# Modulated block with state-space mixers, gated feed-forward and layer norms

A Trainium2 kernel in Tile, and a series of changes to it. Each change is traced through the code, then its result is given.

`gemv_in` multiplies `sc` by streamed weights into the PSUM tile `pg`; VectorE turns the result into scale and shift for the input, which is stored as high and low F32R parts in `XL` and the context tiles. `first_mm` splits the `w1` weights the same way and accumulates six PSUM banks `pA` over eight `kp` trips, after which `chan`, the `w3` loop and the later projections fill further banks. Between these steps `pump` advances the generator `side_gen`, which issues the other mixers on its own "side" banks as its credit allows. The framework derives the waits from tile accesses, passes a tag's slot on when the earlier tile has had its last access, and orders accesses to one bank of a tile as the code writes them. `chained` adds build-time edges that keep its products in code order.

## The inputs

The reference program's inputs, by name, type and shape:

~~~text
x: float32 [1, 256, 2048]
c: float32 [1, 2048]
ctx: float32 [1, 256, 2048]
c_ctx: float32 [2048]
w_ada: float32 [1, 2048, 12288]
b_ada: float32 [1, 12288]
w_in: float32 [1, 2048, 3600]
w_out: float32 [1, 2048, 2048]
ln1_g: float32 [1, 2048]
ln1_b: float32 [1, 2048]
ln2_g: float32 [1, 2048]
ln2_b: float32 [1, 2048]
s5_a_re: float32 [1, 2, 32, 64]
s5_a_im: float32 [1, 2, 32, 64]
s5_b_re: float32 [1, 2, 32, 64, 16]
s5_b_im: float32 [1, 2, 32, 64, 16]
s5_c_re: float32 [1, 2, 32, 16, 64]
s5_c_im: float32 [1, 2, 32, 16, 64]
s5_log_step: float32 [1, 2, 32]
s5_d: float32 [1, 512]
s5_glu_w: float32 [1, 512, 512]
s5_glu_b: float32 [1, 512]
sg_ln_g: float32 [1, 512]
sg_ln_b: float32 [1, 512]
sg_w: float32 [1, 4, 128, 128]
sg_b: float32 [1, 4, 128]
pool_w: float32 [1, 4, 128, 128]
pool_b: float32 [1, 512]
pool_scale: float32 [1, 512]
m2_conv_w: float32 [1, 4, 1024]
m2_conv_b: float32 [1, 1024]
m2_dt_bias: float32 [1, 2, 8]
m2_a_log: float32 [1, 2, 8]
m2_d: float32 [1, 8]
m2_norm_w: float32 [1, 512]
ffn_w_up: float32 [1, 2048, 11264]
ffn_conv_w: float32 [1, 3, 3, 5632]
ffn_conv_b: float32 [1, 5632]
ffn_w_down: float32 [1, 5632, 2048]
~~~

## The kernel

This version passes the check below. Parts that the changes do not touch are left out, as marked.

~~~python
import math
from contextlib import ExitStack
import numpy as np
import concourse.bass as bass
import concourse.tile as tile
from concourse import mybir
F32 = mybir.dt.float32
F32R = mybir.dt.float32r
I32 = mybir.dt.int32
AF = mybir.ActivationFunctionType
ALU = mybir.AluOpType
P = 128
D = 2048
T = 256
KT = D // P
F = 5632
FT = F // P
ALPHA = 2.0 ** 0.25
LN_EPS = 1e-5
RMS_EPS = 1e-5
G5 = 32
Q = 8
NCH = T // Q
C_ADA = 0
C_LN = 96
C_GLUB = 160
C_PB = 164
C_PS = 168
C_CB = 172
C_CW = 180
C_DC = 212
C_NW = 216
C_FW = 220
C_FB = C_FW + 9 * FT
C_SD = C_FB + FT
NCOL = C_SD + G5
W2_ORDER = [22, 23, 24, 25, 26, 27, 16, 17, 18, 19, 4, 5, 6, 7]
def prep(i):
# ... lines 39 to 58 left out
    def cols(a):
        a = np.asarray(a).reshape(-1, P)
        return a.T
    parts = [pcol(b) for b in np.asarray(i["b_ada"]).reshape(6, D)]
    parts += [pcol(i[n]) for n in ("ln1_g", "ln1_b", "ln2_g", "ln2_b")]
# ... lines 64 to 94 left out
    sel = np.repeat(np.eye(8, dtype=np.float32), 64, axis=1)
    out = dict(xT=xT, cT=c, wa01=wa01, wa24=wa24, wa5=wa5, w1=w1, w2=w2, w3=w3, wdt=wdt, wo=wo, wu=wu, wd=wd, pc=pc, s5p=s5p, s5b=s5b,
               s5c=s5c, glu=glu, sgw=sgw, plw=plw, r16=r16, rsg=rsg, cst=cst, band=band, sel=sel)
    return {n: f(a) for n, a in out.items()}
def build(tc, A, out, dbg=None):
    nc = tc.nc
    es = ExitStack()
    V, S, PE, GP, SY = nc.vector, nc.scalar, nc.tensor, nc.gpsimd, nc.sync
    def dump(name, ap):
        if dbg and name in dbg:
            SY.dma_start(out=dbg[name], in_=ap)
    base = es.enter_context(tc.tile_pool(name="base", bufs=1))
    wp = es.enter_context(tc.tile_pool(name="wp", bufs=2))
    psg = es.enter_context(tc.tile_pool(name="psg", bufs=1, space=bass.MemoryType.PSUM))
    dr = es.enter_context(tc.tile_pool(name="dr", bufs=1, space=bass.MemoryType.DRAM))
    lnp = es.enter_context(tc.tile_pool(name="lnp", bufs=1))
    mx = ExitStack()
    M = mx.enter_context(tc.tile_pool(name="M", bufs=1))
    psx = {}
    def banks(main, side_):
        if psx:
            psx["es"].close()
        psx["es"] = ExitStack()
        psx["pool"] = psx["es"].enter_context(tc.tile_pool(name="ps", bufs=1, space=bass.MemoryType.PSUM))
        psx["n"] = dict(main=main, side=side_)
    def bank(name="bank", tag="main"):
        if tag == "pg":
            return psg.tile([P, 512], F32, tag="pg", name=name)
        return psx["pool"].tile([P, 512], F32, tag=tag, name=name, bufs=psx["n"][tag])
    banks(6, 1)
    raws = [(wp, "raw", RAW_BUFS)] * RAW_BUFS
    lpos = [0]
    def load(src, n=1024):
        r = raws[lpos[0] % len(raws)]
        lpos[0] += 1
        t = r[0].tile([P, 1024], F32, tag=r[1], name="raw", bufs=r[2]) if isinstance(r, tuple) else r
        SY.dma_start(out=t[:, :n], in_=src)
        return t
    rings = [[(wp, "wh", W_BUFS, 512)], [(wp, "wl", W_BUFS, 512)]]
    rpos = [0, 0]
    def wtile(n):
        r = rings[n]
        pool, tag, bufs, w = r[rpos[n] % len(r)]
        rpos[n] += 1
        return pool.tile([P, w], F32R, tag=tag, name="wh" if n == 0 else "wl", bufs=bufs)
    def split(src, n=512):
        h, l = wtile(0), wtile(1)
        S.copy(h[:, :n], src)
        V.tensor_sub(out=l[:, :n], in0=src, in1=h[:, :n])
        return h, l
    def pieces(raw, n=1024):
        for o in range(0, n, 512):
            w = min(512, n - o)
            h, l = split(raw[:, o:o + w], w)
            yield o, w, h, l
    def mm3(pt, wh, wl, x, first, last):
        chained(PE.matmul(pt.rearrange("p (n t) -> p n t", n=2), lhsT=wh, rhs=x, start=first, stop=False, skip_group_check=True))
        chained(PE.matmul(pt[:, :T], lhsT=wl, rhs=x[:, 0], start=False, stop=last, skip_group_check=True))
    def both(pt, t):
        S.copy(t, pt[:, T:2 * T])
        tt(t, pt[:, :T], t, AD)
        return t
    def ts(o, i, a, op0, b=None, op1=None):
        if b is None:
            V.tensor_scalar(out=o, in0=i, scalar1=a, scalar2=None, op0=op0)
        else:
            V.tensor_scalar(out=o, in0=i, scalar1=a, scalar2=b, op0=op0, op1=op1)
    def tt(o, a, b, op):
        V.tensor_tensor(out=o, in0=a, in1=b, op=op)
    def stt(o, a, s, b, op0, op1):
        V.scalar_tensor_tensor(out=o, in0=a, scalar=s, in1=b, op0=op0, op1=op1)
    seq = [None]
    def chained(made):
        ins = made.ins
        if seq[0] is not None:
            tc.add_manual_dep(ins, seq[0].name, mybir.DependencyInfo(mybir.DependencyClass.NoSync, mybir.DependencyReason.DATA),
                              reason="order of the products")
        seq[0] = ins
    MU, AD, SU = ALU.mult, ALU.add, ALU.subtract
    lo, hi = slice(0, 64), slice(64, 128)
    ready = set()
    state = dict(credit=0.0, spent=0.0, need=None, done=False)
    def pump(us):
        state["credit"] += us
        while not state["done"] and state["spent"] < state["credit"]:
            if state["need"] is not None and state["need"] not in ready:
                state["spent"] = max(state["spent"], state["credit"] - LAG)
                return
            r = next(side, None)
            if r is None:
                state["done"] = True
            elif isinstance(r, str):
                state["need"] = r
            else:
                state["spent"] += r
    def drain_side():
        pump(1e9)
        assert state["done"], state["need"]
    cst = base.tile([P, 6, P], F32, name="cst")
    pc = base.tile([P, NCOL], F32, name="pc")
    cT = base.tile([P, KT, 2], F32, name="cT")
    sc = base.tile([P, KT, 32], F32, name="sc")
# ... lines 197 to 200 left out
    b1p = base.tile([P, KT], F32, name="b1p")
    mc = base.tile([P, KT, 4], F32, name="mc")
    mm = base.tile([P, 4, KT], F32, name="mm")
    eps = base.tile([P, 2], F32, name="eps")
    V.memset(eps[:, 0:1], LN_EPS)
    V.memset(eps[:, 1:2], RMS_EPS)
    XL = base.tile([P, 2, KT, T], F32R, name="XL")
    shapes = {"xa": [P, 2, 12, T], "xb": [P, 2, 4, T]}
    def ctx_tiles(dtype, name):
        return [base.tile(shapes[t], dtype, tag=t, name=name + t) for t in ("xa", "xb")]
    xc = ctx_tiles(F32R, "c")
    XC = lambda n, k: xc[0][:, n, k] if k < 12 else xc[1][:, n, k - 12]
    mix2 = lambda k: G_["mix"][0][:, :, k] if k < 12 else G_["mix"][1][:, :, k - 12]
    mix = lambda n, k: G_["mix"][0][:, n, k] if k < 12 else G_["mix"][1][:, n, k - 12]
    tab = M.tile([P, 54, G5], F32, tag="tab", name="tab")
    bb = M.tile([P, 2, G5, 16], F32, tag="P4", name="bb")
    C5 = M.tile([P, 2, G5, 16], F32, tag="P5", name="C5")
    pw = M.tile([P, 2, 2, 8, G5], F32, tag="pw", name="pw")
    dtr = M.tile([P, 4, 16], F32, name="dtr")
    Z = M.tile([P, 4096], F32, name="Z")
    def zs(n, shape=None):
        a = Z[:, n * 1024:(n + 1) * 1024]
        if shape is None:
            return a
        names = " ".join("abcd"[:len(shape)])
        return a.rearrange(f"p ({names}) -> p {names}", **dict(zip("abcd", shape)))
    xbc = []
    G_ = {}
    def conv1d(n, pt, ns):
        o = xbc[n]
        pv = pt[:, :ns * T].rearrange("p (s t) -> p s t", s=ns)
        wc = lambda k: pc[:, C_CW + k * 8 + n:C_CW + k * 8 + n + 1]
        S.activation(out=o, in_=pv, func=AF.Identity, scale=wc(2), bias=pc[:, C_CB + n:C_CB + n + 1])
        for k, sh in ((0, 2), (1, 1)):
            stt(o[:, :, sh:], pv[:, :, :T - sh], wc(k), o[:, :, sh:], MU, AD)
        stt(o[:, :, :T - 1], pv[:, :, 1:], wc(3), o[:, :, :T - 1], MU, AD)
        S.activation(out=o, in_=o, func=AF.Silu)
    tabn = [0]
    def tb(n=1):
        s = tab[:, tabn[0]:tabn[0] + n, :]
        tabn[0] += n
        return s[:, 0, :] if n == 1 else s
    def cmul(o_r, o_i, ar_, ai_, br_, bi_, t0, t1):
        tt(t0, ar_, br_, MU)
        tt(t1, ai_, bi_, MU)
        tt(o_r, t0, t1, SU)
        tt(t0, ar_, bi_, MU)
        tt(t1, ai_, br_, MU)
        tt(o_i, t0, t1, AD)
    MAGIC = 12582912.0
    def side_gen():
# ... lines 252 to 338 left out
        tu = M.tile([P, 2048], F32, tag="U", name="tu")
        tq = tu[:, 0:1024].rearrange("p (c g h) -> p c g h", c=2, g=G5)
        def gb(a):
            return a.unsqueeze(2).to_broadcast([P, G5, 16])
        cmul(bb[:, 0], bb[:, 1], gb(fr), gb(fi), Braw[:, 0], Braw[:, 1], tq[:, 0], tq[:, 1])
        yield 3.6
# ... lines 345 to 350 left out
        def bt(a, n):
            return a.unsqueeze(1).to_broadcast([P, n, G5])
        sq_r, sq_i = [ar], [ai]
        for d in range(8):
# ... lines 355 to 373 left out
        xb = M.tile([P, 3584], F32, tag="XB", name="xb")
        Cbd = xb[:, 0:2048].rearrange("p (c g d h) -> p c g d h", c=2, g=G5, d=2)
        V.memset(xb[:, 0:2048], 0.0)
        for d_, rows in enumerate((lo, hi)):
            V.tensor_copy(out=Cbd[rows, 0, :, d_], in_=C5[rows, 0])
            ts(Cbd[rows, 1, :, d_], C5[rows, 1], -1.0, MU)
        yield 4.0
        K5 = M.tile([P, 2, G5, 16], F32, tag="K5", name="K5")
        tmp = zs(2, (2, 4, 8, 16))
        half = base.tile([P, 4, 2, 4, P], F32, tag="dT", name="half")
        Xm = xb[:, 2048:3072].rearrange("p (c g q h) -> p c g q h", c=2, g=4, q=8)
        mis = []
        sh = [P, 4, 8, 16]
        for e in range(8):
            g = slice(4 * e, 4 * e + 4)
            mi = half[:, e - 4] if e >= 4 else M.tile([P, 2, 4, P], F32, tag=f"q{e}", name="mi")
            mis.append(mi)
            pr, pi = (pwx[:, c_, :, g].rearrange("p q g -> p g q").unsqueeze(3).to_broadcast(sh) for c_ in range(2))
            br, bi = (bb[:, c_, g, :].unsqueeze(2).to_broadcast(sh) for c_ in range(2))
            cmul(Xm[:, 0], Xm[:, 1], pr, pi, br, bi, tmp[:, 0], tmp[:, 1])
            for c_ in range(2):
                pt = bank("tr", "side")
                for n in range(4):
                    PE.transpose(pt[:, n * P:(n + 1) * P], Xm[:, c_, n].rearrange("p q h -> p (q h)"), ident)
                S.copy(mi[:, c_], pt.rearrange("p (g m) -> p g m", g=4))
            pk = bank("pk", "side")
            for c_ in range(2):
                for n in range(4):
# ... lines 402 to 404 left out
            S.copy(kt_, pk[:, 0:P])
            pk = bank("pk", "side")
            PE.transpose(pk[:, 0:P], kt_, ident)
            S.copy(K5[:, :, g], pk[:, :P].rearrange("p (g d h) -> p d g h", g=4, d=2))
            yield 3.6
        yield "u"
        U = M.tile([P, G5, 64], F32, tag="U", name="U")
        for q in range(8):
            (GP, SY, (GP, SY)[q % 2])[BR].dma_start(out=U[q * 16:(q + 1) * 16], in_=G_["dU"].rearrange("(g h) q c -> h q g c", h=16)[:, q])
        Sth = [Z[:, n * 2048:n * 2048 + 2048].rearrange("p (c g k) -> p c g k", c=2, g=16) for n in range(2)]
        for e in range(8):
            g = slice(4 * (e % 4), 4 * (e % 4) + 4)
            St = Sth[e // 4]
            pS = bank("pS", "side")
            for c_ in range(2):
                for n in range(4):
                    PE.matmul(pS[:, (c_ * 4 + n) * 64:(c_ * 4 + n) * 64 + 64], lhsT=mis[e][:, c_, n],
                              rhs=U[:, 4 * e + n], start=True, stop=True)
            pv = pS.rearrange("p (c g s) -> p c g s", c=2, g=4)
            S.copy(St[lo, :, g], pv[lo])
# ... lines 425 to 428 left out
        wk = base.tile([P, 4096], F32, tag="dT", name="wk")
        def scan_level(src, dst, d, g0, n):
            sh = [P, 2, 16, n]
            A_r, A_i = (a_[:, g0:g0 + 16].unsqueeze(1).unsqueeze(3).to_broadcast(sh)
                        for a_ in (sq_r[3 + d], sq_i[3 + d]))
            t0 = wk[:, 0:32 * n].rearrange("p (c g k) -> p c g k", c=2, g=16)
            t1 = wk[:, 1024:1024 + 32 * n].rearrange("p (c g k) -> p c g k", c=2, g=16)
            tt(t0, src, A_r, MU)
            tt(t1, src, A_i, MU)
            tt(dst, dst, t0, AD)
            tt(dst[:, 0], dst[:, 0], t1[:, 1], SU)
            tt(dst[:, 1], dst[:, 1], t1[:, 0], AD)
# ... lines 441 to 460 left out
        zz = M.tile([P, 512], F32, tag="P4", name="zz")
# ... lines 462 to 472 left out
        for e in range(8):
            g = slice(4 * e, 4 * e + 4)
            mo = wk[:, 1024 * (e % 2):1024 * (e % 2) + 1024].rearrange("p (c g q h) -> p c g q h", c=2, g=4, q=8)
            tmp = M.tile([P, 2, 4, 8, 16], F32, tag="K5", name="tmp") if e == 0 else tmp
# ... lines 477 to 506 left out
        dY = dr.tile([512, 8, NCH], F32, name="dY")
# ... lines 508 to 511 left out
        wk2 = base.tile([P, 4096], F32, tag="dT", name="wk2")
# ... lines 513 to 518 left out
        vals = M.tile([P, 4, T], F32, tag="P5", name="vals")
        nval = [0, 0]
        def val_tile(w=0):
            nval[w] += 1
            return vals[:, 2 * w + nval[w] % 2]
        def mix_put(k, val):
            S.copy(mix(0, k), val)
            V.tensor_sub(out=mix(1, k), in0=val, in1=mix(0, k))
            dump(f"mix{k}", val)
        r16 = M.tile([P, 32], F32, name="r16")
        GP.dma_start(out=r16, in_=A["r16"].partition_broadcast(P))
        tab2 = M.tile([P, 27, 64], F32, tag="tab", name="tab2")
# ... lines 531 to 571 left out
        Btk = M.tile([P, 4, 256], F32, tag="K5", name="Btk")
# ... lines 573 to 583 left out
        hsb = base.tile(shapes["xb"], F32, tag="xb", name="hsb")
        hs, h2 = (hsb[:, n].rearrange("p (d g) t -> p d g t", d=2) for n in range(2))
        xde = M.tile([P, 4, 512], F32, tag="U", name="xde")
# ... lines 587 to 611 left out
        yT = M.tile([P, 4, T], F32, tag="P4", name="yT")
        cumr = vals[:, 0]
        GP.dma_start(out=sel[0:8], in_=A["sel"])
        for c_ in range(2):
            tok = slice(c_ * P, (c_ + 1) * P)
            dAm = M.tile([P, 16, P], F32, tag="U", name="dAm")
# ... lines 618 to 621 left out
            E = zs(1, (8, P))
# ... lines 623 to 629 left out
            G = tab3[:, 0:512].rearrange("p (d g i) -> p d g i", d=2, g=2)
# ... lines 631 to 647 left out
            for hh in range(2):
                Wt = M.tile([P, 2, 4, P], F32, tag="K5", name="Wt")
# ... lines 650 to 658 left out
            for d_ in range(2):
# ... lines 660 to 666 left out
                ec = M.tile([P, 512], F32, tag="pw", name="ec")
# ... lines 668 to 681 left out
        glu = M.tile([P, 2048], F32, tag="U", name="glu")
# ... lines 683 to 715 left out
        yield "v"
        vv = G_["vv"]
        st6 = M.tile([P, 2, 4, 6], F32, name="st6")
        mv = M.tile([P, 2, 4, 2], F32, name="mv")
# ... lines 720 to 723 left out
        rs = M.tile([P, 2, 4], F32, name="rs")
        S.activation(out=rs, in_=mv[:, :, :, 1], func=AF.Sqrt, bias=eps[:, 0:1])
        V.reciprocal(out=rs, in_=rs)
        yield 2.5
# ... lines 728 to 734 left out
        for h in range(4):
            pt = bank("sg", "side")
            for c_ in range(2):
                PE.matmul(pt[:, c_ * P:(c_ + 1) * P], lhsT=vv[:, c_, h * P:(h + 1) * P],
                          rhs=sgw[:, h * P:(h + 1) * P], start=True, stop=True)
            vh = vv[:, :, h * P:(h + 1) * P]
            tt(vh, pt[:, :T].rearrange("p (c i) -> p c i", c=2),
               rsb[:, h * P:(h + 1) * P].unsqueeze(1).to_broadcast([P, 2, P]), AD)
            yield 0.7
        yield "p"
        pp = G_["pp"]
        for w in range(4):
            pt = bank("pl", "side")
            for s in range(2):
                c0, c1 = (0, 136) if s == 0 else (120, T)
                PE.matmul(pt[:, c0:c1], lhsT=pp[:, s, w * P:(w + 1) * P],
                          rhs=band[:, (4 * s + w) * 136:(4 * s + w + 1) * 136], start=(s == 0), stop=(s == 1),
                          skip_group_check=True)
            pd = val_tile(1)
            S.copy(pd, pt[:, :T])
            pt = bank("pl2", "side")
            PE.matmul(pt[:, :T], lhsT=plw[:, w * P:(w + 1) * P], rhs=pd, start=True, stop=True)
            val = val_tile()
            ts(val, pt[:, :T], pc[:, C_PB + w:C_PB + w + 1], AD, pc[:, C_PS + w:C_PS + w + 1], MU)
            mix_put(8 + w, val)
            yield 1.0
    side = side_gen()
    NA = 6
    def gemv_in(kp):
        xm = zs(kp % 2, (2, 2, T))
        if kp > 0:
            SY.dma_start(out=xm.rearrange("p k s t -> p (k s t)"), in_=A["xT"][kp])
        else:
            pre = base.tile([P, 4, 1024], F32, tag="dT", name="pre")
        pg = bank("pg", "pg")
        for k2 in range(8):
            if kp == 0 and k2 >= RAW_BUFS:
                a = pre[:, k2 - RAW_BUFS]
                SY.dma_start(out=a, in_=A["wa01"][kp, k2])
            else:
                a = load(A["wa01"][kp, k2])
            if kp == 0 and k2 == 3:
                SY.dma_start(out=pc[:, 0:C_LN], in_=A["pc"][:, 0:C_LN])
                V.tensor_scalar_add(out=b1p, in0=pc[:, C_ADA + KT:C_ADA + 2 * KT], scalar1=1.0)
                SY.dma_start(out=xm.rearrange("p k s t -> p (k s t)"), in_=A["xT"][kp])
            if k2 == 7:
                ws = []
                wu_ = M.tile([P, 2, NA * P], F32, tag="U", name="w1") if kp > 1 else None
                for n in range(2):
                    w = M.tile([P, NA * P], F32, tag=f"q{2 + n}", name="w1") if kp < 2 else wu_[:, n]
                    SY.dma_start(out=w, in_=A["w1"][2 * kp + n])
                    ws.append(w)
            for kk in range(2):
                k = 2 * k2 + kk
                for j in range(4):
                    chained(PE.matmul(pg[32 * j:32 * j + 32, 0:P], lhsT=sc[:, k], rhs=a[:, kk * 512 + j * P:kk * 512 + (j + 1) * P],
                                           start=(k == 0), stop=(k == KT - 1)))
            yield None
        tr = lnp.tile([P, 4, 32], F32, tag="lsq", name="tr", bufs=2)
        V.transpose(out=tr.rearrange("p b r -> p (b r)"), in_=pg[:, 0:P])
        kt = slice(2 * kp, 2 * kp + 2)
        for m, b in ((0, pc[:, C_ADA:C_ADA + KT]), (1, b1p)):
            tt(mc[:, kt, 2 * m:2 * m + 2], tr[:, 2 * m:2 * m + 2, 0:2], b[:, kt].unsqueeze(2).to_broadcast([P, 2, 2]),
               AD)
        for n in range(2):
            k = 2 * kp + n
            for s in range(2):
                V.tensor_scalar(out=xm[:, n, s], in0=xm[:, n, s], scalar1=mc[:, k, 2 + s:3 + s],
                                scalar2=mc[:, k, s:s + 1], op0=MU, op1=AD)
            for s, (xh, xl) in enumerate(((XL[:, 0, k], XL[:, 1, k]), (XC(0, k), XC(1, k)))):
                S.copy(xh, xm[:, n, s])
                V.tensor_sub(out=xl, in0=xm[:, n, s], in1=xh)
        yield ws
    pA = [bank(f"pA{n}") for n in range(NA)]
    def mm_two(pt, wh, wl, c, k):
        for w, n in ((wh, 0), (wh, 1), (wl, 0)):
            for s, x in ((0, XL[:, n, k]), (1, XC(n, k))):
                chained(PE.matmul(pt[:, s * T:(s + 1) * T], lhsT=w[:, c], rhs=x,
                                       start=(k == 0 and n == 0 and s == 0 and w is wh),
                                       stop=(k == KT - 1 and w is wl and s == 1), skip_group_check=True))
    def first_mm(kp, ws):
        for n in range(2):
            for o, w, wh, wl in pieces(ws[n], NA * P):
                for m in range(w // P):
                    mm_two(pA[o // P + m], wh, wl, slice(m * P, (m + 1) * P), 2 * kp + n)
                    if m % 2 == 1:
                        yield
    g0 = gemv_in(0)
    for r in g0:
        ws = r
    SY.dma_start(out=pc[:, C_LN:], in_=A["pc"][:, C_LN:])
    for kp in range(8):
        g = gemv_in(kp + 1) if kp < 7 else iter(())
        f = first_mm(kp, ws)
        for n in range(4):
            next(g, None)
            next(g, None)
            next(f)
            pump(P1)
        for r in g:
            pass
        for _ in f:
            pump(P1)
        ws = r
    G_["dU"] = dr.tile([512, 8, 64], F32, name="dU")
    ut = zs(2, (2, 512))
    for n in range(4):
        u4 = ut[:, n % 2].rearrange("p (q s c) -> p q s c", q=8, s=2)
        src = pA[n].rearrange("p (s c q) -> p q s c", s=2, q=8)
        S.copy(u4[:, :, 0], src[:, :, 1])
        (S.copy if BC == 0 else V.tensor_copy)(u4[:, :, 1], src[:, :, 0])
        (GP, SY)[BW].dma_start(out=G_["dU"][n * P:(n + 1) * P], in_=ut[:, n % 2].rearrange("p (q c) -> p q c", q=8))
    ready.add("u")
    XB = M.tile([P, 3584], F32, tag="XB", name="XB")
    xbc += [XB[:, n * 512:(n + 1) * 512].rearrange("p (s t) -> p s t", s=2) for n in range(6)]
    xbc += [XB[:, 3072 + n * T:3072 + (n + 1) * T].rearrange("p (s t) -> p s t", s=1) for n in range(2)]
    for n in range(2):
        conv1d(n, pA[4 + n], 2)
    banks(NMAIN, 7 - NMAIN)
    def gemv(m):
        pg = bank("pg", "pg")
        for k in range(KT):
            a = [load(A["wa24"][m - 2, k, hf]) for hf in range(2)]
            for j in (2, 3, 0, 1):
                chained(PE.matmul(pg[32 * j:32 * j + 32], lhsT=sc[:, k], rhs=a[j // 2][:, (j % 2) * 512:(j % 2 + 1) * 512],
                                  start=(k == 0), stop=(k == KT - 1)))
            if k < KT - 1:
                yield
        for n in range(2):
            tr = lnp.tile([P, 8, 32], F32, tag="lsq", name="trb", bufs=2)
            V.transpose(out=tr.rearrange("p b r -> p (b r)"), in_=pg[:, n * 256:n * 256 + 256])
            o = C_ADA + m * KT + n * 8
            tt(mm[:, m - 2, n * 8:n * 8 + 8], tr[:, :, 0], pc[:, o:o + 8], AD)
        yield
    def gemvs(ms):
        for m in ms:
            yield from gemv(m)
    gm_it = gemvs((2, 3, 4))
    clk = [0.0, 0.0]
    def tick(us):
        clk[0] += us
        pump(us * RATIO)
        while clk[1] < clk[0]:
            clk[1] += GSTEP
            next(gm_it, None)
    def hp_pieces(src):
        with tc.high_priority(offset=HP):
            raw = load(src)
        g = pieces(raw)
        while True:
            with tc.high_priority(offset=HP):
                r = next(g, None)
            if r is None:
                return
            yield r
    def chan(pt, idx, ns):
        for hf in range(2):
            for o, w, wh, wl in hp_pieces(A["w2"][idx, hf]):
                with tc.high_priority(offset=HP):
                    for j in range(4):
                        k = hf * 8 + o // P + j
                        c = slice(j * P, (j + 1) * P)
                        if ns == 1:
                            mm3(pt, wh[:, c], wl[:, c], XL[:, :, k], k == 0, k == KT - 1)
                        else:
                            mm_two(pt, wh, wl, c, k)
                tick(1.3 * ns)
    for n in range(4):
        pt = bank()
        chan(pt, n, 2)
        conv1d(2 + n, pt, 2)
    rdt = load(A["wdt"], 256)
    dp = M.tile([P, 608], F32R, tag="P4", name="dp")
    dpk = dp[:, 0:512].rearrange("p (k c h) -> p k c h", k=KT, c=2)
    rv = rdt[:, :256].rearrange("p (k h) -> p k h", k=KT)
    V.tensor_copy(out=dpk[:, :, 0], in_=rv)
    V.tensor_sub(out=dpk[:, :, 1], in0=rv, in1=dpk[:, :, 0])
    V.tensor_copy(out=dp[:, 512:608], in_=rdt[:, 0:96])
    pdt = bank("pdt")
    for k in range(KT):
        for n in range(2):
            for s, x in ((0, XL[:, n, k]), (1, XC(n, k))):
                chained(PE.matmul(pdt[:, s * T:(s + 1) * T], lhsT=dp[:, k * 32:k * 32 + P], rhs=x,
                                       start=(k == 0 and n == 0 and s == 0), stop=(k == KT - 1 and n == 1 and s == 1),
                                       skip_group_check=True))
    pdt2 = bank("pdt2")
    for s in range(2):
        dts = lnp.tile([P, T], F32, tag="lsq", name="dts", bufs=2)
        S.copy(dts[0:32], pdt[0:32, s * T:(s + 1) * T])
        for n in range(2):
            PE.transpose(pdt2[:, (2 * s + n) * 32:(2 * s + n + 1) * 32], dts[0:32, n * P:(n + 1) * P], ident[0:32, 0:32])
    V.tensor_reduce(out=dtr, in_=pdt2[:, :P].rearrange("p (n c h) -> p n h c", n=4, c=2), op=AD,
                    axis=mybir.AxisListType.X)
    ready.add("ctx")
    tick(7.0)
    for n in range(2):
        pt = bank()
        chan(pt, 4 + n, 1)
        conv1d(6 + n, both(pt, lnp.tile([P, T], F32, tag="lsq", name="cs", bufs=2)), 1)
    G_["zT"] = M.tile([P, 4, T], F32, tag="q0", name="zT")
    for n in range(4):
        pt = bank()
        chan(pt, 6 + n, 1)
        S.activation(out=G_["zT"][:, n], in_=both(pt, G_["zT"][:, n]), func=AF.Silu)
    ready.add("z")
    G_["vv"] = M.tile([P, 2, 512], F32, tag="q2", name="vv")
    G_["pp"] = M.tile([P, 2, 512], F32, tag="q3", name="pp")
    for m in range(2):
        pt = [bank() for _ in range(2)]
        for ch in range(8):
            for o, w, wh, wl in hp_pieces(A["w3"][m, ch]):
                k = ch * 2 + o // 512
                with tc.high_priority(offset=HP):
                    for h in range(2):
                        r = slice(h * P, (h + 1) * P)
                        chained(PE.matmul(pt[h], lhsT=XL[:, 0, k, r], rhs=wh, start=(k == 0), stop=False))
                        chained(PE.matmul(pt[h], lhsT=XL[:, 0, k, r], rhs=wl, start=False, stop=False))
                        chained(PE.matmul(pt[h], lhsT=XL[:, 1, k, r], rhs=wh, start=False, stop=(k == KT - 1)))
                tick(1.3)
        for h in range(2):
            if m == 0:
                S.activation(out=G_["vv"][:, h], in_=pt[h], func=AF.Gelu_apprx_tanh)
            else:
                S.copy(G_["pp"][:, h], pt[h])
        ready.add("vp"[m])
    uT = M.tile([P, 4, T], F32, tag="q1", name="uT")
    for n in range(4):
        pt = bank()
        chan(pt, 10 + n, 1)
        S.activation(out=uT[:, n], in_=both(pt, uT[:, n]), func=AF.Gelu_apprx_tanh)
        if n == 2:
            drain_side()
    for n in range(4):
        val = G_["val"]()
        tt(val.rearrange("p (c i) -> p c i", c=2), G_["vv"][:, :, n * P:(n + 1) * P],
           uT[:, n].rearrange("p (c i) -> p c i", c=2), MU)
        G_["put"](4 + n, val)
    dT = base.tile([P, KT, T], F32, tag="dT", name="dT")
    def ln_acc(ct, pt, msrc, res, a12, sh_):
        d = dT[:, ct]
        stt(d, pt[:, :T], msrc[:, ct:ct + 1], res, MU, AD)
        stt(d, pt[:, T:2 * T], msrc[:, ct:ct + 1], d, MU, AD)
        if ct == 0:
            p1 = bank("sh")
            PE.matmul(p1[:, :T], lhsT=ones, rhs=d, start=True, stop=True)
            S.activation(out=sh_, in_=p1[:, :T], func=AF.Copy, scale=1.0 / P)
            tt(d, d, sh_, SU)
            V.tensor_copy(out=a12[:, 0], in_=d)
            S.activation(out=a12[:, 1], in_=d, func=AF.Square)
            return None
        s2_ = lnp.tile([P, T], F32, tag="lsq", name="lsq", bufs=2)
        S.activation(out=s2_, in_=d, func=AF.Square)
        if ct < KT - 1:
            tt(a12[:, 0], a12[:, 0], d, AD)
            tt(a12[:, 1], a12[:, 1], s2_, AD)
        return s2_
    def ln_stats(a12, s2_):
        pt = bank("lst")
        for n, last in ((0, dT[:, KT - 1]), (1, s2_)):
            for h in range(2):
                tok = slice(h * P, (h + 1) * P)
                o = pt[:, 2 * n + h:2 * n + h + 1]
                PE.matmul(o, lhsT=a12[:, n, tok], rhs=ones[:, 0:1], start=True, stop=False)
                PE.matmul(o, lhsT=last[:, tok], rhs=ones[:, 0:1], start=False, stop=True)
        st = lnp.tile([P, 6], F32, tag="st", name="st", bufs=2)
        ts(st[:, 0:4], pt[:, 0:4], 1.0 / D, MU)
        pb = [bank("lsb") for _ in range(2)]
        for n in range(4):
            if n == 2:
                stt(st[:, 4:6], st[:, 0:2], -1.0, st[:, 0:2], MU, MU)
                tt(st[:, 4:6], st[:, 4:6], st[:, 2:4], AD)
                ts(st[:, 4:6], st[:, 4:6], 0.0, ALU.max)
                S.activation(out=st[:, 4:6], in_=st[:, 4:6], func=AF.Sqrt, bias=eps[:, 0:1])
                V.reciprocal(out=st[:, 2:4], in_=st[:, 4:6])
            PE.matmul(pb[n // 2][:, (n % 2) * P:(n % 2 + 1) * P], lhsT=st[:, n:n + 1].to_broadcast([P, P]), rhs=ident, start=True, stop=True)
        return pb[0][:, :T], pb[1][:, :T]
    def sqrt_table():
        o = lnp.tile([P, 1], F32, tag="st1", name="st1", bufs=2)
        tc.keep_in_program_order(S.activation(out=o, in_=eps[:, 0:1], func=AF.Sqrt))
    def b2(a):
        return a.unsqueeze(1).to_broadcast([P, 2, T])
    a12 = lnp.tile([P, 2, T], F32, name="a12")
    shf = lnp.tile([P, T], F32, name="shf")
    ares = None
    for c0, cn in [(0, NWO)] + [(ct, 1) for ct in range(NWO, KT)]:
        cts = range(c0, c0 + cn)
        for ct in cts:
            if ct == QCT:
                if QW < 2:
                    for n in range(2):
                        rings[n] += [(M, f"q{2 * n}", 1, 1024), (M, f"q{2 * n + 1}", 1, 1024)][QW:]
                raws += [(M, f"q{n}", 1) for n in ((), (0, 2), (0, 1, 2, 3))[QW]]
            if ct % 2 == 0:
                ares = zs((3, 1)[(ct // 2) % 2])[:, 0:512].rearrange("p (j t) -> p j t", j=2)
                SY.dma_start(out=ares, in_=A["xT"][ct // 2].rearrange("p (j t) -> p j t", j=2)[:, :, :T])
                S.mul(ares, ares, ALPHA)
        pts = [bank(name="po") for _ in cts]
# ... lines 1032 to 1053 left out
    fp = es.enter_context(tc.tile_pool(name="fp", bufs=2))
# ... lines 1055 to 1057 left out
    gm = lnp.tile([P, 4, KT], F32, name="gm")
# ... lines 1059 to 1074 left out
    gR = fp.tile([P, 2, FT - KT, T], F32R, name="gR", bufs=1)
    GR = FT - KT
# ... lines 1077 to 1088 left out
    HM = XL
# ... lines 1090 to 1092 left out
    def half_up(idx):
        pt = bank(name="pu")
        for hf in range(2):
            for o, w, wh, wl in pieces(load(A["wu"][idx, hf])):
                for j in range(4):
                    k = hf * 8 + o // P + j
                    c = slice(j * P, (j + 1) * P)
                    mm3(pt, wh[:, c], wl[:, c], HM[:, :, k], k == 0, k == KT - 1)
        return pt
    def gemv5():
        pg = bank("pg", "pg")
        for hf in range(2):
            acc = fp.tile([P, KT * 64], F32, tag="hm", name="acc", bufs=1)
# ... lines 1106 to 1118 left out
    for f in range(FT):
# ... lines 1120 to 1127 left out
        pg = ups[2 * f] if 2 * f < NUP else both(ups[2 * f], lnp.tile([P, T], F32, tag="lsq", name="both", bufs=2))
        o = fp.tile([P, T], F32, tag="cv", name="cv")
# ... lines 1130 to 1145 left out
        pv = ups[2 * f + 1] if 2 * f + 1 < NUP else both(ups[2 * f + 1], lnp.tile([P, T], F32, tag="lsq", name="both", bufs=2))
# ... lines 1147 to 1156 left out
    b12 = lnp.tile([P, 2, T], F32, tag="a12", name="b12")
    shg = lnp.tile([P, T], F32, tag="shf", name="shg")
    for ct in range(KT):
        pt = bank(name="pdn")
        if ct > 0:
            tt(dT[:, ct], dT[:, ct], shg, SU)
        k = 0
        for s in range(0, FT, 8):
            m = min(8, FT - s)
            for o, w, wh, wl in pieces(load(A["wd"][ct, :, s * P:(s + m) * P], m * P), m * P):
                for j in range(4):
                    c = slice(j * P, (j + 1) * P)
                    mm3(pt, wh[:, c], wl[:, c], gT2(k), k == 0, k == FT - 1)
                    k += 1
        s2l = ln_acc(ct, pt, mm[:, 3], dT[:, ct], b12, shg)
        if ct == 0:
            sqrt_table()
    mean, rstd = ln_stats(b12, s2l)
    rm = fp.tile([P, 2, T], F32, tag="hm", name="rm", bufs=1)
    S.copy(rm[:, 0], mean)
    S.copy(rm[:, 1], rstd)
    def affine(eng, ct):
        d = dT[:, ct]
        if eng is S:
            S.activation(out=d, in_=d, func=AF.Identity, scale=lg(2)[:, ct:ct + 1], bias=lg(3)[:, ct:ct + 1])
        else:
            eng.tensor_scalar(out=d, in0=d, scalar1=lg(2)[:, ct:ct + 1], scalar2=lg(3)[:, ct:ct + 1], op0=MU, op1=AD)
    def store(c0, c1):
        SY.dma_start(out=out[:, c0 * T:c1 * T], in_=dT[:, c0:c1].rearrange("p c t -> p (c t)"))
    for ct in range(0, KT - NGP, 2):
        d = dT[:, ct:ct + 2]
        tt(d, d, b2(mean), SU)
        tt(d, d, b2(rstd), MU)
        for n in range(2):
            affine(V if ct + n in VAF else S, ct + n)
        store(ct, ct + 2)
    for ct in range(KT - NGP, KT):
        d = dT[:, ct]
        GP.tensor_tensor(out=d, in0=d, in1=rm[:, 0], op=SU)
        GP.tensor_tensor(out=d, in0=d, in1=rm[:, 1], op=MU)
        affine(S, ct)
        if (ct - KT + NGP) % 2 == 1:
            store(ct - 1, ct + 1)
    psx["es"].close()
    es.close()
QW = 2
QCT = 2
BW = 0
BR = 0
BC = 0
NGP = 4
VAF = (4, 7)
NSP = 2
G5S = 4
NWO = 2
RAW_BUFS = 5
W_BUFS = 4
RATIO = 1.0
GSTEP = 5.0
P1 = 2.2
HP = 0
NMAIN = 3
NUP = 2
LAG = 4.0
def kernel(**inputs):
    import concourse.bacc as _bacc
    from concourse.bass_utils import run_bass_kernel_spmd as _run
    nc = _bacc.Bacc("TRN2", target_bir_lowering=False, num_devices=1)
    arrays, A = {}, {}
    for name, a in prep(inputs).items():
        arrays[f"in_{name}"] = a
        A[name] = nc.dram_tensor(f"in_{name}", a.shape, mybir.dt.from_np(a.dtype), kind="ExternalInput").ap()
    out = nc.dram_tensor("out_0", (P, KT * T), F32, kind="ExternalOutput").ap()
    with tile.TileContext(nc, schedule_with_timeline_sim=True) as tc:
        build(tc, A, out)
    r = _run(nc, [arrays], core_ids=[0])
    got = np.asarray(r.results[0]["out_0"])
    return np.ascontiguousarray(got.reshape(4, 32, KT, T).transpose(3, 0, 2, 1).reshape(1, T, D))
~~~

## The check

Each version is built for the chip and then run in the instruction-level simulator with its race detector on. The run must end, and the outputs must be finite and agree with the reference within bounds. A version can fail by a data race (a PSUM bank conflict among them), a semaphore race, a deadlock, NaN or inf, wrong values, a read of memory that it has not written, or a refusal by the build. The simulator fills memory that was never written with NaN and refuses most reads of bytes that still belong to an earlier tile. Tile gives a tile its slot at its first write; tiles of one tag take their slots in the order in which the code first writes them, while other ready work may be reordered; a deadlock over slots is found when the kernel is built.

## Change 1, to the kernel above

~~~diff
--- before.py
+++ after.py
@@ -380,12 +380,15 @@
         yield 4.0
         K5 = M.tile([P, 2, G5, 16], F32, tag="K5", name="K5")
         tmp = zs(2, (2, 4, 8, 16))
-        half = base.tile([P, 4, 2, 4, P], F32, tag="dT", name="half")
+        half = None
         Xm = xb[:, 2048:3072].rearrange("p (c g q h) -> p c g q h", c=2, g=4, q=8)
         mis = []
         sh = [P, 4, 8, 16]
         for e in range(8):
             g = slice(4 * e, 4 * e + 4)
+            if e == 4:
+                raws[:] = [r for r in raws if isinstance(r, tuple)]
+                half = base.tile([P, 4, 2, 4, P], F32, tag="dT", name="half")
             mi = half[:, e - 4] if e >= 4 else M.tile([P, 2, 4, P], F32, tag=f"q{e}", name="mi")
             mis.append(mi)
             pr, pi = (pwx[:, c_, :, g].rearrange("p q g -> p g q").unsqueeze(3).to_broadcast(sh) for c_ in range(2))
@@ -766,22 +769,19 @@
             SY.dma_start(out=xm.rearrange("p k s t -> p (k s t)"), in_=A["xT"][kp])
         else:
             pre = base.tile([P, 4, 1024], F32, tag="dT", name="pre")
+            raws.extend(pre[:, n] for n in range(4))
         pg = bank("pg", "pg")
         for k2 in range(8):
-            if kp == 0 and k2 >= RAW_BUFS:
-                a = pre[:, k2 - RAW_BUFS]
-                SY.dma_start(out=a, in_=A["wa01"][kp, k2])
-            else:
-                a = load(A["wa01"][kp, k2])
+            a = load(A["wa01"][kp, k2])
             if kp == 0 and k2 == 3:
                 SY.dma_start(out=pc[:, 0:C_LN], in_=A["pc"][:, 0:C_LN])
                 V.tensor_scalar_add(out=b1p, in0=pc[:, C_ADA + KT:C_ADA + 2 * KT], scalar1=1.0)
                 SY.dma_start(out=xm.rearrange("p k s t -> p (k s t)"), in_=A["xT"][kp])
             if k2 == 7:
                 ws = []
-                wu_ = M.tile([P, 2, NA * P], F32, tag="U", name="w1") if kp > 1 else None
+                wu_ = M.tile([P, 2, NA * P], F32, tag="U", name="w1") if kp > 2 else None
                 for n in range(2):
-                    w = M.tile([P, NA * P], F32, tag=f"q{2 + n}", name="w1") if kp < 2 else wu_[:, n]
+                    w = M.tile([P, NA * P], F32, tag=f"q{(2, 0, 2)[kp] + n}", name="w1") if kp < 3 else wu_[:, n]
                     SY.dma_start(out=w, in_=A["w1"][2 * kp + n])
                     ws.append(w)
             for kk in range(2):
@@ -790,6 +790,10 @@
                     chained(PE.matmul(pg[32 * j:32 * j + 32, 0:P], lhsT=sc[:, k], rhs=a[:, kk * 512 + j * P:kk * 512 + (j + 1) * P],
                                            start=(k == 0), stop=(k == KT - 1)))
             yield None
+        with tc.high_priority(offset=FIRST):
+            streams(kp, xm, pg)
+        yield ws
+    def streams(kp, xm, pg):
         tr = lnp.tile([P, 4, 32], F32, tag="lsq", name="tr", bufs=2)
         V.transpose(out=tr.rearrange("p b r -> p (b r)"), in_=pg[:, 0:P])
         kt = slice(2 * kp, 2 * kp + 2)
@@ -804,8 +808,7 @@
             for s, (xh, xl) in enumerate(((XL[:, 0, k], XL[:, 1, k]), (XC(0, k), XC(1, k)))):
                 S.copy(xh, xm[:, n, s])
                 V.tensor_sub(out=xl, in0=xm[:, n, s], in1=xh)
-        yield ws
-    pA = [bank(f"pA{n}") for n in range(NA)]
+    pA = [bank(f"pA{n}", "main" if n < NMAIN else "side") for n in range(NA)]
     def mm_two(pt, wh, wl, c, k):
         for w, n in ((wh, 0), (wh, 1), (wl, 0)):
             for s, x in ((0, XL[:, n, k]), (1, XC(n, k))):
@@ -814,7 +817,13 @@
                                        stop=(k == KT - 1 and w is wl and s == 1), skip_group_check=True))
     def first_mm(kp, ws):
         for n in range(2):
-            for o, w, wh, wl in pieces(ws[n], NA * P):
+            it = pieces(ws[n], NA * P)
+            while True:
+                with tc.high_priority(offset=FIRST):
+                    r = next(it, None)
+                if r is None:
+                    break
+                o, w, wh, wl = r
                 for m in range(w // P):
                     mm_two(pA[o // P + m], wh, wl, slice(m * P, (m + 1) * P), 2 * kp + n)
                     if m % 2 == 1:
@@ -830,11 +839,11 @@
             next(g, None)
             next(g, None)
             next(f)
-            pump(P1)
+            pump(P1[kp > 2])
         for r in g:
             pass
         for _ in f:
-            pump(P1)
+            pump(P1[kp > 2])
         ws = r
     G_["dU"] = dr.tile([512, 8, 64], F32, name="dU")
     ut = zs(2, (2, 512))
@@ -850,7 +859,6 @@
     xbc += [XB[:, 3072 + n * T:3072 + (n + 1) * T].rearrange("p (s t) -> p s t", s=1) for n in range(2)]
     for n in range(2):
         conv1d(n, pA[4 + n], 2)
-    banks(NMAIN, 7 - NMAIN)
     def gemv(m):
         pg = bank("pg", "pg")
         for k in range(KT):
@@ -1213,7 +1221,8 @@
 W_BUFS = 4
 RATIO = 1.0
 GSTEP = 5.0
-P1 = 2.2
+P1 = (1.8, 0.95)
+FIRST = 400
 HP = 0
 NMAIN = 3
 NUP = 2
~~~

This change keeps `pre`'s slices in the `raws` ring until `half` is made, moves early `w1` tiles to other tags, adds priorities and lower `pump` credits, labels `pA` banks main or side, and drops the second `banks` call. Two things are to be checked: whether the "side" slots can hold `pA[3]` to `pA[5]` beside `side_gen`'s banks, and whether no `pre` slice is used after `half` takes `dT`.

`banks(6, 1)` still runs, and the second call `banks(NMAIN, 7 - NMAIN)` is gone, so tag "main" keeps six slots and tag "side" one. With `NMAIN = 3`, `pA[3]`, `pA[4]` and `pA[5]` all use "side". In `kp == 0` the second step of `first_mm` writes `pA[3]` and the third writes `pA[4]`. Both accumulate over k = 0 to 15, and `pA[3]` is last read by the copies into `u4`, behind the whole `kp` loop.

The first product into `pA[4]` waits for the only side slot. `pA[3]` holds it until its products for k = 1 to 15 and those copies are done. Those products go through `chained`, behind the waiting product of `pA[4]`. The circle is closed: three accumulators must live at once in one slot.

For `pre`, the filter on `raws` drops the slices before `half` is made, and `gemv_in` issues a slice's eight products before its next yield. The build is stuck at `pA[4]` regardless.

Verdict: it deadlocks.

Result: the version deadlocked.

~~~text
DeadlockException: Deadlock detected!
Tile tab2_3629 (needed by I-3633, InstActivation from kernel.py::541) is waiting for a slot of tag 'tab' of pool 'M' (bufs=1); all of that tag's slots are held by tab_91.
Tile wh_637 (needed by I-639, InstTensorCopy from kernel.py::142) is waiting for a slot of tag 'wh' (without tag= or offset=, a tile's tag is its name) of pool 'wp' (bufs=4); all of that tag's slots are held by wh_343, wh_414, wh_474, wh_517.
Tile pA4_101 (needed by I-347, InstMatmult from kernel.py::815) is waiting for a slot of tag 'side' of pool 'ps' (bufs=1); all of that tag's slots are held by pA3_100.
[cut]
~~~

## Change 2, to the kernel above

~~~diff
--- before.py
+++ after.py
@@ -111,17 +111,13 @@
     mx = ExitStack()
     M = mx.enter_context(tc.tile_pool(name="M", bufs=1))
     psx = {}
-    def banks(main, side_):
-        if psx:
-            psx["es"].close()
-        psx["es"] = ExitStack()
-        psx["pool"] = psx["es"].enter_context(tc.tile_pool(name="ps", bufs=1, space=bass.MemoryType.PSUM))
-        psx["n"] = dict(main=main, side=side_)
+    psx["es"] = ExitStack()
+    psx["pool"] = psx["es"].enter_context(tc.tile_pool(name="ps", bufs=1, space=bass.MemoryType.PSUM))
+    psx["n"] = dict(main=NMAIN, side=7 - NMAIN)
     def bank(name="bank", tag="main"):
         if tag == "pg":
             return psg.tile([P, 512], F32, tag="pg", name=name)
         return psx["pool"].tile([P, 512], F32, tag=tag, name=name, bufs=psx["n"][tag])
-    banks(6, 1)
     raws = [(wp, "raw", RAW_BUFS)] * RAW_BUFS
     lpos = [0]
     def load(src, n=1024):
@@ -380,12 +376,15 @@
         yield 4.0
         K5 = M.tile([P, 2, G5, 16], F32, tag="K5", name="K5")
         tmp = zs(2, (2, 4, 8, 16))
-        half = base.tile([P, 4, 2, 4, P], F32, tag="dT", name="half")
+        half = None
         Xm = xb[:, 2048:3072].rearrange("p (c g q h) -> p c g q h", c=2, g=4, q=8)
         mis = []
         sh = [P, 4, 8, 16]
         for e in range(8):
             g = slice(4 * e, 4 * e + 4)
+            if e == 4:
+                raws[:] = [r for r in raws if isinstance(r, tuple)]
+                half = base.tile([P, 4, 2, 4, P], F32, tag="dT", name="half")
             mi = half[:, e - 4] if e >= 4 else M.tile([P, 2, 4, P], F32, tag=f"q{e}", name="mi")
             mis.append(mi)
             pr, pi = (pwx[:, c_, :, g].rearrange("p q g -> p g q").unsqueeze(3).to_broadcast(sh) for c_ in range(2))
@@ -790,6 +789,10 @@
                     chained(PE.matmul(pg[32 * j:32 * j + 32, 0:P], lhsT=sc[:, k], rhs=a[:, kk * 512 + j * P:kk * 512 + (j + 1) * P],
                                            start=(k == 0), stop=(k == KT - 1)))
             yield None
+        with tc.high_priority(offset=FIRST):
+            streams(kp, xm, pg)
+        yield ws
+    def streams(kp, xm, pg):
         tr = lnp.tile([P, 4, 32], F32, tag="lsq", name="tr", bufs=2)
         V.transpose(out=tr.rearrange("p b r -> p (b r)"), in_=pg[:, 0:P])
         kt = slice(2 * kp, 2 * kp + 2)
@@ -804,8 +807,7 @@
             for s, (xh, xl) in enumerate(((XL[:, 0, k], XL[:, 1, k]), (XC(0, k), XC(1, k)))):
                 S.copy(xh, xm[:, n, s])
                 V.tensor_sub(out=xl, in0=xm[:, n, s], in1=xh)
-        yield ws
-    pA = [bank(f"pA{n}") for n in range(NA)]
+    pA = [bank(f"pA{n}", "main" if n < NMAIN else "side") for n in range(NA)]
     def mm_two(pt, wh, wl, c, k):
         for w, n in ((wh, 0), (wh, 1), (wl, 0)):
             for s, x in ((0, XL[:, n, k]), (1, XC(n, k))):
@@ -814,7 +816,13 @@
                                        stop=(k == KT - 1 and w is wl and s == 1), skip_group_check=True))
     def first_mm(kp, ws):
         for n in range(2):
-            for o, w, wh, wl in pieces(ws[n], NA * P):
+            it = pieces(ws[n], NA * P)
+            while True:
+                with tc.high_priority(offset=FIRST):
+                    r = next(it, None)
+                if r is None:
+                    break
+                o, w, wh, wl = r
                 for m in range(w // P):
                     mm_two(pA[o // P + m], wh, wl, slice(m * P, (m + 1) * P), 2 * kp + n)
                     if m % 2 == 1:
@@ -830,11 +838,11 @@
             next(g, None)
             next(g, None)
             next(f)
-            pump(P1)
+            pump(P1[kp > 2])
         for r in g:
             pass
         for _ in f:
-            pump(P1)
+            pump(P1[kp > 2])
         ws = r
     G_["dU"] = dr.tile([512, 8, 64], F32, name="dU")
     ut = zs(2, (2, 512))
@@ -850,7 +858,6 @@
     xbc += [XB[:, 3072 + n * T:3072 + (n + 1) * T].rearrange("p (s t) -> p s t", s=1) for n in range(2)]
     for n in range(2):
         conv1d(n, pA[4 + n], 2)
-    banks(NMAIN, 7 - NMAIN)
     def gemv(m):
         pg = bank("pg", "pg")
         for k in range(KT):
@@ -1213,7 +1220,8 @@
 W_BUFS = 4
 RATIO = 1.0
 GSTEP = 5.0
-P1 = 2.2
+P1 = (1.8, 0.95)
+FIRST = 400
 HP = 0
 NMAIN = 3
 NUP = 2
~~~

This change fixes the PSUM split at `NMAIN` main and `7 - NMAIN` side slots, spreads `pA` over both, makes `half` later, raises the priority of `streams` and `pieces`, and lowers the `pump` credits. Two things are to be checked: whether the side slots suffice for `pA[3]` to `pA[5]` plus `side_gen`'s banks, and whether `xb` can be released for `XB` at the new pace.

`psx["n"]` is three main and four side slots from the start. `pA[0]` to `pA[2]` fill main; `pA[3]` to `pA[5]` take three side slots, which leaves `side_gen` one, the number `banks(6, 1)` gave it. In its loop over `e`, `tr` takes four transposes and is emptied by the copy into `mi`. The first `pk` is emptied by `S.copy(kt_, pk[:, 0:P])`, the second by the copy into `K5`. Each bank is read out before the next is written, so one slot keeps turning over.

The first phase now credits 18 × 1.8 + 30 × 0.95 = 60.9 instead of 105.6; `side_gen` has yielded 54.6 at the end of that loop, so all its steps still stand in the code before `conv1d` first writes `XB`. `XB` then waits for the last access to `xb`, which holds `Cbd` and `Xm`. Those steps read nothing from `XB`, and their transposes are not `chained`. The copies into `u4` free `pA[3]`, and only `pA[4]` and `pA[5]` wait for `conv1d`; the loop needs no more than the one side slot that `pA[3]` to `pA[5]` leave. The loop finishes, `xb` is released, and `conv1d` frees the other two.

Verdict: it passes the check.

Result: the version passed the check.

## Change 3, to the kernel above

~~~diff
--- before.py
+++ after.py
@@ -809,9 +809,9 @@
     def mm_two(pt, wh, wl, c, k):
         for w, n in ((wh, 0), (wh, 1), (wl, 0)):
             for s, x in ((0, XL[:, n, k]), (1, XC(n, k))):
-                chained(PE.matmul(pt[:, s * T:(s + 1) * T], lhsT=w[:, c], rhs=x,
-                                       start=(k == 0 and n == 0 and s == 0 and w is wh),
-                                       stop=(k == KT - 1 and w is wl and s == 1), skip_group_check=True))
+                PE.matmul(pt[:, s * T:(s + 1) * T], lhsT=w[:, c], rhs=x,
+                          start=(k == 0 and n == 0 and s == 0 and w is wh),
+                          stop=(k == KT - 1 and w is wl and s == 1), skip_group_check=True)
     def first_mm(kp, ws):
         for n in range(2):
             for o, w, wh, wl in pieces(ws[n], NA * P):
@@ -827,9 +827,9 @@
         g = gemv_in(kp + 1) if kp < 7 else iter(())
         f = first_mm(kp, ws)
         for n in range(4):
+            next(f)
             next(g, None)
             next(g, None)
-            next(f)
             pump(P1)
         for r in g:
             pass
@@ -854,10 +854,12 @@
     def gemv(m):
         pg = bank("pg", "pg")
         for k in range(KT):
-            a = [load(A["wa24"][m - 2, k, hf]) for hf in range(2)]
-            for j in (2, 3, 0, 1):
-                chained(PE.matmul(pg[32 * j:32 * j + 32], lhsT=sc[:, k], rhs=a[j // 2][:, (j % 2) * 512:(j % 2 + 1) * 512],
-                                  start=(k == 0), stop=(k == KT - 1)))
+            for hf in range(2):
+                a = load(A["wa24"][m - 2, k, hf])
+                for jj in range(2):
+                    j = 2 * hf + jj
+                    PE.matmul(pg[32 * j:32 * j + 32], lhsT=sc[:, k], rhs=a[:, jj * 512:(jj + 1) * 512],
+                              start=(k == 0), stop=(k == KT - 1))
             if k < KT - 1:
                 yield
         for n in range(2):
~~~

This change issues the products of `mm_two` and `gemv` without `chained`, takes each `first_mm` step of the inner four-trip loop before the `gemv_in` steps, and loads and uses `gemv`'s halves one at a time. Two things are to be checked: whether `mm_two`'s single `start` product precedes all others into its `pt` bank, and whether the `raw`, `wh` and `wl` slots can always be released under the new order.

`mm_two` issues six products per call into one `pt` of 512 F32 columns, which is one 2 KiB bank. Only the first product of the first call has `start`. The Trainium skill's page "PSUM — Partial Sum Buffer" says that such a product clears the written-bits of the whole bank on the quadrants it writes, so the columns `T:2 * T` depend on it too. All six write one bank of one tile, and the framework orders those in code order, disjoint columns included. The `start` product stays first.

In `gemv` each `a` is read by the two products directly after its load. Between the two pieces of one `hp_pieces` load, `tick` adds at most 2.6 against `GSTEP = 5.0`, so at most one `gemv` step claims `raw` slots. A piece's products all precede the next `split` in the code, so `wh` and `wl` slots come back. The eighth `next(g, None)` loads a new `w1` before step six splits the last of `ws[1]`; beside the `ws[1]` already loaded, that split needs only `wh` and `wl` slots, never the new `w1`. No wait turns back on itself.

Verdict: it passes the check.

Result: the version passed the check.

## Change 4, on top of change 3

~~~diff
--- before.py
+++ after.py
@@ -787,8 +787,8 @@
             for kk in range(2):
                 k = 2 * k2 + kk
                 for j in range(4):
-                    chained(PE.matmul(pg[32 * j:32 * j + 32, 0:P], lhsT=sc[:, k], rhs=a[:, kk * 512 + j * P:kk * 512 + (j + 1) * P],
-                                           start=(k == 0), stop=(k == KT - 1)))
+                    PE.matmul(pg[32 * j:32 * j + 32, 0:P], lhsT=sc[:, k], rhs=a[:, kk * 512 + j * P:kk * 512 + (j + 1) * P],
+                              start=(k == 0), stop=(k == KT - 1))
             yield None
         tr = lnp.tile([P, 4, 32], F32, tag="lsq", name="tr", bufs=2)
         V.transpose(out=tr.rearrange("p b r -> p (b r)"), in_=pg[:, 0:P])
~~~

This change issues the `gemv_in` products into `pg` without `chained`, so no added edge orders them among themselves or against other products. Two things are to be checked: whether each 32-partition group of `pg` starts with its `k == 0` product and is complete when `V.transpose` reads it, and whether the `raw`, `pre` and `w1` tiles can be released in any order that PE may now take.

The 64 products of one `gemv_in` write `pg[32 * j:32 * j + 32, 0:P]`: sixteen values of k for each of four j, with `start=(k == 0)`. The Trainium skill's page "PSUM — Partial Sum Buffer" limits what a `start` clears to the bank on the 32-partition quadrants written, so each j clears only its own group. All 64 share one bank of one tile, which the framework keeps in code order, so k = 0 comes first. `V.transpose` reads `pg[:, 0:P]` after the loop and waits for every product. Tag "pg" has one slot, so the next `gemv_in` writes only after that read.

Each load feeds eight products before the next `yield None`, and they need only `sc`, the load and `pg`. Five loads of `kp == 0` use `raw`; three use `pre`, released after 24 products. `w1` is read only by `split` in `first_mm`, whose products need `XL` and `XC` from the `gemv_in` already finished in the code. Slots of a tag still go out in code order, so no free choice on PE lets a later tile take an earlier one's slot.

Verdict: it passes the check.

Result: the version passed the check.
